# A change to a kernel

A Trainium2 kernel in raw Bass. Each change is traced through the code before it is run; then its result is given, and at the end why.

## The inputs

From the reference program:

~~~python
D_MODEL = 1024
BATCH = 1
SEQ = 1024
DEPTH = 2
ROPE_THETA = 10000.0
NORM_EPS = 1e-6
Q_BLOCK = 128
DIFF_HEADS = 4
DIFF_HEAD_DIM = 64
DIFF_QK_WIDTH = DIFF_HEADS * 2 * DIFF_HEAD_DIM
DIFF_WIDTH = DIFF_HEADS * 2 * DIFF_HEAD_DIM
DIFF_SUBLN_EPS = 1e-5
MLA_HEADS = 4
MLA_NOPE_DIM = 64
MLA_ROPE_DIM = 32
MLA_V_DIM = 64
MLA_Q_RANK = 256
MLA_KV_RANK = 128
MLA_WIDTH = MLA_HEADS * MLA_V_DIM
RET_HEADS = 4
RET_QK_DIM = 64
RET_V_DIM = 64
RET_CHUNK = 128
RET_QK_WIDTH = RET_HEADS * RET_QK_DIM
RET_WIDTH = RET_HEADS * RET_V_DIM
RET_GN_EPS = 1e-6
MIX_WIDTH = DIFF_WIDTH + MLA_WIDTH + RET_WIDTH
IN_SIZES = (DIFF_QK_WIDTH, DIFF_QK_WIDTH, DIFF_WIDTH,
            MLA_Q_RANK, MLA_KV_RANK, MLA_ROPE_DIM,
            RET_QK_WIDTH, RET_QK_WIDTH, RET_WIDTH, RET_WIDTH)
IN_COLS = sum(IN_SIZES)
FFN_HIDDEN = -(-8 * D_MODEL // (3 * 256)) * 256
kernel_name = "hybrid_diff_mla_retention_block"
_drawn_inputs = setup_inputs
def setup_inputs(seed: int = 0) -> dict:
    key = jax.random.key(seed)
    ks = jax.random.split(key, 24)
    f32 = jnp.float32
    L = DEPTH
    def dense(k, shape, fan_in):
        return jax.random.normal(k, shape, f32) * (fan_in ** -0.5)
    def gain(k, shape):
        return 1.0 + 0.01 * jax.random.normal(k, shape, f32)
    x = jax.random.normal(ks[0], (BATCH, SEQ, D_MODEL), f32)
    positions = (jnp.arange(SEQ, dtype=jnp.int32)[None, :]
                 + jax.random.randint(ks[1], (BATCH, 1), 0, 1024, dtype=jnp.int32))
    return {
        "x": x,
        "positions": positions,
        "attn_norm": gain(ks[2], (L, D_MODEL)),
        "w_in": dense(ks[3], (L, D_MODEL, IN_COLS), D_MODEL),
        "diff_lam_q1": 0.1 * jax.random.normal(ks[4], (L, DIFF_HEAD_DIM), f32),
        "diff_lam_k1": 0.1 * jax.random.normal(ks[5], (L, DIFF_HEAD_DIM), f32),
        "diff_lam_q2": 0.1 * jax.random.normal(ks[6], (L, DIFF_HEAD_DIM), f32),
        "diff_lam_k2": 0.1 * jax.random.normal(ks[7], (L, DIFF_HEAD_DIM), f32),
        "diff_subln": gain(ks[8], (L, 2 * DIFF_HEAD_DIM)),
        "mla_q_norm": gain(ks[9], (L, MLA_Q_RANK)),
        "mla_w_uq": dense(ks[10], (L, MLA_Q_RANK, MLA_HEADS * (MLA_NOPE_DIM + MLA_ROPE_DIM)), MLA_Q_RANK),
        "mla_kv_norm": gain(ks[11], (L, MLA_KV_RANK)),
        "mla_w_ukv": dense(ks[12], (L, MLA_KV_RANK, MLA_HEADS * (MLA_NOPE_DIM + MLA_V_DIM)), MLA_KV_RANK),
        "ret_gn_w": gain(ks[13], (L, RET_WIDTH)),
        "ret_gn_b": 0.01 * jax.random.normal(ks[14], (L, RET_WIDTH), f32),
        "w_out": dense(ks[15], (L, MIX_WIDTH, D_MODEL), MIX_WIDTH),
        "ffn_norm": gain(ks[16], (L, D_MODEL)),
        "w_gate": dense(ks[17], (L, D_MODEL, FFN_HIDDEN), D_MODEL),
        "w_up": dense(ks[18], (L, D_MODEL, FFN_HIDDEN), D_MODEL),
        "w_down": dense(ks[19], (L, FFN_HIDDEN, D_MODEL), FFN_HIDDEN),
        "final_norm": gain(ks[20], (D_MODEL,)),
    }
def setup_inputs(seed=0):
    import zlib
    import numpy as np
    out = dict(_drawn_inputs(seed))
    spreads = {}
    factors = {'attn_norm': 3.706,
     'diff_subln': 7.842,
     'mla_q_norm': 8.0,
     'mla_kv_norm': 8.0,
     'ret_gn_w': 8.0,
     'ret_gn_b': 8.0,
     'ffn_norm': 6.233,
     'final_norm': 5.914}
    for name, (base, spread) in spreads.items():
        noise = np.random.default_rng([zlib.crc32(name.encode()), seed]).standard_normal(out[name].shape)
        drawn = base * np.exp(spread * noise) if base else spread * noise
        out[name] = jnp.asarray(drawn.astype(out[name].dtype))
    for name, factor in factors.items():
        out[name] = (out[name] * factor).astype(out[name].dtype)
    return out
~~~

## The kernel

This version passes the check below. Parts that the changes do not touch are left out, as marked.

~~~python
import math
from contextlib import ExitStack
import numpy as np
import concourse.bass as bass
from concourse import mybir
F32 = mybir.dt.float32
F32R = mybir.dt.float32r
I32 = mybir.dt.int32
ALU = mybir.AluOpType
ACT = mybir.ActivationFunctionType
AX_X = mybir.AxisListType.X
P = 128
# ... lines 13 to 15 left out
T = SEQ // P
KD = D // P
DESC = range(T - 1, -1, -1)
DIFF_HEADS, DIFF_DIM = 4, 64
MLA_HEADS, NOPE, ROPE, MLA_V = 4, 64, 32, 64
MLA_QK = NOPE + ROPE
Q_RANK, KV_RANK = 256, 128
RET_HEADS, RET_DIM = 4, 64
RET_PAIRS = RET_HEADS // 2
# ... lines 25 to 29 left out
RET_W = RET_HEADS * RET_DIM
# ... lines 31 to 33 left out
COL_RET = COL_MLA + MLA_COLS
# ... lines 35 to 40 left out
CH_DIFF, CH_MLA, CH_UKV, CH_RET, CH_OUT, CHUNKS = 0, 4, 5, 6, 8, 10
Z_MLA, Z_RET, Z_UNITS = 4 * T, 5 * T, 7 * T
ROPE_RET = 4 * T
ATT_UNITS = DIFF_HEADS * T + MLA_HEADS * T
def groups_of_four(t):
    return (t + 4) // 4
PT_RINGS = sum(groups_of_four(t) for t in range(T))
RING = 2 * KD + 4 * (T + PT_RINGS) + (T + 4 * (T + PT_RINGS)) + 2 * T + 2 * 2 * KD
PARTS = 4
# ... lines 50 to 54 left out
def diff_rings():
    ring, after = 2 * KD, {}
    for a in DIFF_STEPS:
# ... lines 58 to 63 left out
        for u in diff_transposes(a)[len(early):]:
            ring += 1
            after[u] = ring
# ... lines 67 to 73 stand in the diff
    s_exp=2 * DIFF_HEADS * T + MLA_HEADS * T,
    inv_sum=ATT_UNITS, lam_ratio=DIFF_HEADS * T, p_ready=DIFF_HEADS * T, pv_done=ATT_UNITS, o_free=ATT_UNITS,
    o_sq=DIFF_HEADS * T, o_ms=3 * DIFF_HEADS * T, o_rr=DIFF_HEADS * T, o_out=ATT_UNITS,
# ... lines 77 to 83 stand in the diff
    fg_in0=32 * GROUPS, fg_in1=32 * GROUPS, fd_in=16 * GROUPS, f_hi=3 * GROUPS, f_lo=3 * GROUPS,
    gu_done=4 * GROUPS, f_silu=4 * GROUPS, f_mul=4 * GROUPS, f_ahi=4 * GROUPS, f_act=4 * GROUPS,
# ... lines 86 to 112 left out
def hybrid_block_kernel(nc, x, positions, attn_norm, w_in, diff_lam_q1, diff_lam_k1, diff_lam_q2, diff_lam_k2,
# ... lines 114 to 121 left out
    KB = 1024
    HT, WSLOT, XREG, EREG, MREG, CREG = 0, 64 * KB, 128 * KB, 160 * KB, 176 * KB, 200 * KB
    def sb(name, shape, dt, at):
        return nc.alloc_sbuf_tensor_at(name, shape, dt, offset=base + at)
    ht_hi = sb("ht_hi", [P, KD, SEQ], F32R, HT)
    ht_lo = sb("ht_lo", [P, KD, SEQ], F32R, HT + 32 * KB)
    def weight(name, shape, at):
        size = 4 * int(np.prod(shape[1:]))
        return (sb(name + "_hi", shape, F32R, at), sb(name + "_lo", shape, F32R, at + size),
                sb(name + "_raw", shape, F32, at + size))
    slots = [WSLOT, WSLOT + 32 * KB]
    w_diff = [weight(f"w_diff{i}", [P, KD, 3 * P], slots[i]) for i in range(2)]
# ... lines 134 to 140 stand in the diff
    X = sb("X", [P, T, D], F32, XREG)
    mixed_rows = sb("mixed_rows", [P, T, D], F32, XREG)
# ... lines 143 to 150 left out
    m_v = sb("m_v", [P, T, MLA_HEADS, 2, MLA_V], F32R, XREG + 16 * KB)
# ... lines 152 to 155 left out
    mpt_hi = [pt_hi, sb("mpt_hi1", [P, T, P], F32R, slots[1])]
    mpt_lo = [pt_lo, sb("mpt_lo1", [P, T, P], F32R, slots[1] + 4 * KB)]
    rope_a = [sb(f"rope_a{i}", [P, 4, 2, 32], F32, MREG + (8 + i) * KB) for i in range(2)]
    rope_b = [sb(f"rope_b{i}", [P, 4, 2, 32], F32, MREG + (10 + i) * KB) for i in range(2)]
# ... lines 160 to 166 stand in the diff
    cn = sb("cn", [P, 3, P], F32, EREG)
    ct_hi = sb("ct_hi", [P, 3, P], F32R, EREG + 1536)
# ... lines 169 to 176 left out
    gn_b = sb("gn_b", [P, RET_W], F32, EREG + 3 * KB)
    rt_hi = [sb(f"rt_hi{i}", [P, 3, P], F32R, EREG + 4 * KB + 1536 * i) for i in range(2)]
# ... lines 179 to 199 stand in the diff
    act_lo = sb("act_lo", [P, GM, SEQ], F32R, EREG + 8 * KB)
    f_gate = [sb(f"f_gate{i}", [P, 512], F32, MREG + 2 * i * KB) for i in range(2)]
# ... lines 202 to 231 left out
    xz = small(2, 4)
    cd = small(2)
    lam_const = small(2)
    m_mx = [keep(f"m_mx{i}", [P, MLA_V]) for i in range(2)]
# ... lines 236 to 247 left out
    inv_sum = small(4, 2)
# ... lines 249 to 256 left out
    bn = small(2, 2, 6)
# ... lines 258 to 266 left out
    with ctx:
        ctx.enter_context(nc.allow_non_contiguous_dma(reason="columns of gains and positions, a few KB"))
        banks = ctx.enter_context(nc.psum_tensor("banks", [P, 8, 512], F32))
        S = {name: ctx.enter_context(nc.semaphore(name)) for name in PER}
# ... lines 271 to 273 left out
        SCORE = [banks[:, 0:2, :].rearrange("p b n -> p (b n)"), banks[:, 2:4, :].rearrange("p b n -> p (b n)")]
        Z_BANK, O_BANK = 4, 7
# ... lines 276 to 279 left out
        RET_INNER, RET_STATE, RET_OUT = (0, 1), 7, (2, 3)
        def tokens(t, n=1):
            return slice(t * P, (t + n) * P)
        def tile_of(unit):
            return T - 1 - unit % T
        DIFF_UNITS = DIFF_HEADS * T
        qk_ring = diff_rings()
# ... lines 287 to 294 stand in the diff
            sp.dma_start(consts[:], const_dram).then_inc(S["const_in"], 16)
            sp.dma_start(ident[:], const_dram[:, C_IDENT:C_IDENT + P]).then_inc(S["const_in"], 16)
            sp.dma_start(xz[:], const_dram[:, C_XZ:C_XZ + 8]).then_inc(S["const_in"], 16)
# ... lines 298 to 302 left out
            with sp.Fori(0, DEPTH) as L:
# ... lines 304 to 311 left out
                def load_columns(chunk, w, starts, width):
# ... lines 313 to 323 stand in the diff
                sp.wait_ge(S["gu_done"], L * PER["gu_done"] + GU_CREDIT)
                load_diff(0)
                sp.wait_ge(S["fd_done"], L * PER["fd_done"] + D_CREDIT)
# ... lines 327 to 352 left out
                sp.wait_ge(S["z_done"], L * PER["z_done"] + Z_MLA + T)
                load_ret(0)
                for h in range(MLA_HEADS):
# ... lines 356 to 372 stand in the diff
                    arrives(X[:, 4 * half:4 * half + 4, :], x_dram.rearrange("(t p) d -> p t d", p=P)[:, 4 * half:4 * half + 4, :],
# ... lines 374 to 399 left out
        def _(pe):
# ... lines 401 to 404 left out
            def products(bank, pairs, first=True, last=True):
                mm = None
                for i, (lhsT, rhs) in enumerate(pairs):
                    mm = pe.matmul(bank, lhsT, rhs, start=first and i == 0, stop=last and i == len(pairs) - 1)
                return mm
            def split(a, b):
                return [(a[0], b[0]), (a[0], b[1]), (a[1], b[0])]
            with pe.Fori(0, DEPTH) as L:
# ... lines 413 to 432 left out
                def project(u, t, chunk, w, n, parts=(0, 1)):
                    if 0 in parts:
                        pe.wait_ge(S["w_hi"], L * PER["w_hi"] + PARTS * (chunk + 1))
                        pe.wait_ge(S["w_lo"], L * PER["w_lo"] + chunk + 1)
                        if u == Z_MLA:
                            pe.wait_ge(S["o_free"], L * PER["o_free"] + DIFF_UNITS)
                        if T < u <= Z_MLA or u >= Z_MLA + T:
                            pe.wait_ge(S["z_free"], L * PER["z_free"] + u)
                        elif u >= 2:
                            pe.wait_ge(S["z_free"], L * PER["z_free"] + u - 1)
                    bank = banks[:, z_bank(u), 0:n]
                    for part in parts:
                        pairs = [pair for k in range(part * KD // 2, (part + 1) * KD // 2) for pair in
                                 split((ht_hi[:, k, tokens(t)], ht_lo[:, k, tokens(t)]), (w[0][:, k, :], w[1][:, k, :]))]
                        mm = products(bank, pairs, first=part == 0, last=part == 1)
                    if 1 in parts:
                        mm.then_inc(S["z_done"], 1)
# ... lines 450 to 477 left out
                def weighted(bank, hi, lo, v, width):
                    for kb, v_kb in enumerate(v):
                        pe.matmul(bank[:, 0:2 * width], hi[:, kb, :], v_kb.rearrange("p c d -> p (c d)"), start=kb == 0, stop=False)
                        mm = pe.matmul(bank[:, 0:width], lo[:, kb, :], v_kb[:, 0, :], start=False, stop=kb == len(v) - 1)
                    mm.then_inc(S["pv_done"], 1)
# ... lines 483 to 566 left out
                def mla_probs(a):
                    if 0 <= a < MLA_UNITS:
                        pe.wait_ge(S["s_exp"], L * PER["s_exp"] + 2 * DIFF_UNITS + a + 1)
                        transpose_probs(mexpo[a % 2], tile_of(a))
                        mp_ring[a] = ring[0]
                def mla_output(a):
# ... lines 573 to 583 stand in the diff
                    if u >= 1:
# ... lines 585 to 587 left out
                    if u >= 1:
# ... lines 589 to 600 stand in the diff
                def ret_transpose(p, t):
                    n = p * T + t
                    pe.wait_ge(S["r_xz"], L * PER["r_xz"] + n + 1)
# ... lines 604 to 610 left out
                def ret_inner(p, t):
# ... lines 612 to 615 left out
                    hi, lo = rt_hi[n % 2], rt_lo[n % 2]
                    for j in range(2):
                        at_ = slice(64 * j, 64 * j + 64)
                        mm = products(banks[:, RET_INNER[j], 0:P], split((hi[at_, 1, :], lo[at_, 1, :]), (hi[at_, 0, :], lo[at_, 0, :])))
                    mm.then_inc(S["ri_done"], 1)
                    if t < T - 1:
# ... lines 622 to 661 stand in the diff
                ring_empty()
# ... lines 663 to 669 stand in the diff
                    for t in range(T):
# ... lines 671 to 673 left out
                        pairs = [pair for k in range(KD) for pair in
# ... lines 675 to 710 left out
        def _(act):
# ... lines 712 to 718 left out
            with act.Fori(0, DEPTH) as L:
                ring = [0]
                def round_ring():
                    ring[0] += 1
# ... lines 723 to 729 stand in the diff
                    act.wait_ge(S[ready], L * PER[ready] + n)
# ... lines 731 to 734 left out
                def high_rows(gain):
                    for half in range(2):
                        for k in range(KD):
                            r = round_ring()
                            act.activation(ht_hi[:, k, tokens(4 * half, 4)], banks[:, NORM_BANKS[r % 4], :], ACT.Copy,
                                           scale=gain[:, k:k + 1] if gain is not None else 1.0).then_inc(S["tr_hi"], 1)
                def weights(chunk, parts=range(PARTS)):
                    if chunk < CH_MLA:
                        w, n = w_diff[chunk % 2], 3 * (chunk // 2 + 1)
                    elif chunk == CH_MLA:
                        w, n = w_mla, 7
                    elif chunk == CH_UKV:
# ... lines 747 to 755 stand in the diff
                weights(0)
# ... lines 757 to 863 left out
                for a in MLA_STEPS:
                    if 0 <= a - 1 < MLA_UNITS:
                        high_probs(DIFF_UNITS + a - 1, tile_of(a - 1), mpt_hi[(a - 1) % 2], 1)
                    if a + T < MLA_UNITS:
# ... lines 868 to 885 stand in the diff
                        act.wait_ge(S["ri_done"], L * PER["ri_done"] + n - 1)
# ... lines 887 to 898 left out
                def ret_inner(n):
# ... lines 900 to 902 left out
                    act.activation(r_at_hi[:], r_at[:], ACT.Copy).then_inc(S["r_athi"], 1)
# ... lines 904 to 910 stand in the diff
                    if 1 <= n <= RET_UNITS:
                        ret_high_k(n - 1)
# ... lines 913 to 922 stand in the diff
                    act.wait_ge(S[f"fg_in{m}"], L * PER[f"fg_in{m}"] + 32)
                    act.activation(w_gu[m][0][:], w_gu[m][2][:], ACT.Copy).then_inc(S["f_hi"], 1)
# ... lines 925 to 948 left out
        def _(dve):
# ... lines 950 to 975 left out
            with dve.Fori(0, DEPTH) as L:
# ... lines 977 to 1017 left out
                def rotate(z, a, b, t):
                    dve.tensor_tensor(a[:].rearrange("p v s d -> p (v s) d"), z.rearrange("p (v d) -> p v d", d=32),
                                      cos_d[:, t, :].unsqueeze(1).to_broadcast([P, 8, 32]), ALU.mult)
                    return dve.tensor_tensor(b[:], z.rearrange("p (v s d) -> p v s d", v=4, s=2)[:, :, ::-1, :],
                                             sin_d[:, t].unsqueeze(1).to_broadcast([P, 4, 2, 32]), ALU.mult)
# ... lines 1023 to 1029 left out
                    rotate(bank[:, 0:2 * P], rope_a[u % 2], rope_b[u % 2], tile_of(u)).then_inc(S["rope_ab"], 1)
# ... lines 1031 to 1072 left out
                def take_output(dst, bank, width):
                    dve.tensor_reduce(dst, bank[:, 0:2 * width].rearrange("p (c d) -> p d c", c=2), AX_X, ALU.add).then_inc(S["o_free"], 1)
# ... lines 1075 to 1133 left out
                def mla_sum(a):
                    if 0 <= a < MLA_UNITS:
                        dve.wait_ge(S["s_exp"], L * PER["s_exp"] + 2 * DIFF_UNITS + a + 1)
                        if a >= 4:
                            dve.wait_ge(S["o_out"], L * PER["o_out"] + DIFF_UNITS + a - 3)
                        dve.reciprocal(inv_sum[:, a % 4, 0:1], exp_sum[:, a % 2, 0:1]).then_inc(S["inv_sum"], 1)
                def mla_take(a):
# ... lines 1141 to 1147 stand in the diff
                    if u < T:
                        mla_latents(u)
# ... lines 1150 to 1155 stand in the diff
                        low_probs(tile_of(a - 1), mpt_hi[(a - 1) % 2], mpt_lo[(a - 1) % 2])
                    if a + T < MLA_UNITS:
# ... lines 1158 to 1174 stand in the diff
                    r = low_ring()
                    dve.tensor_tensor(rt_lo[n % 2][:].rearrange("p b n -> p (b n)"), banks[:, TR_BANKS[r % 2], 0:3 * P],
                                      rt_hi[n % 2][:].rearrange("p b n -> p (b n)").bitcast(F32), ALU.subtract).then_inc(S["tr_free"], 1)
                def ret_inner(n):
# ... lines 1179 to 1184 left out
                    dve.tensor_tensor(r_at[:].rearrange("p (j n) -> p j n", j=2), banks[:, 0:2, 0:P], decay[:, p, :].rearrange("p (j n) -> p j n", j=2), ALU.mult).then_inc(S["r_at"], 1)
                    if n % T < T - 1:
# ... lines 1187 to 1191 left out
                        if n % T == 0:
                            st = dve.tensor_copy(r_st[:], banks[:, RET_STATE, 0:P])
                        else:
                            st = dve.scalar_tensor_tensor(r_st[:], r_st[:], cd[:, p:p + 1], banks[:, RET_STATE, 0:P], ALU.mult, ALU.add)
                        st.then_inc(S["r_st"], 1)
# ... lines 1197 to 1204 stand in the diff
                    for j in range(2):
                        st = dve.bn_aggr(mv[:, b, j, :], bn[:, b, j, :])
                    st.then_inc(S["r_mv"], 1)
                def ret_normed(n):
                    b = n % 2
                    dve.wait_ge(S["r_rstd"], L * PER["r_rstd"] + n + 1)
# ... lines 1211 to 1217 stand in the diff
                    if 2 <= n < RET_UNITS + 2:
                        ret_inner(n - 2)
# ... lines 1220 to 1265 left out
        def _(pool):
# ... lines 1267 to 1270 left out
            with pool.Fori(0, DEPTH) as L:
# ... lines 1272 to 1282 left out
                def weights(chunk, parts=range(PARTS)):
                    if chunk == CH_UKV:
                        pool.wait_ge(S["w_hi"], L * PER["w_hi"] + PARTS * (chunk + 1))
                        pool.tensor_tensor(w_uq[1][:], w_uq[2][:], w_uq[0][:].bitcast(F32), ALU.subtract)
# ... lines 1287 to 1293 stand in the diff
                        k = slice(i * step, (i + 1) * step)
                        st = pool.tensor_tensor(w[1][:, k, :], w[2][:, k, :], w[0][:, k, :].bitcast(F32), ALU.subtract)
                        if i == PARTS - 1:
                            st.then_inc(S["w_lo"], 1)
                weights(0)
                inverse_roots(0)
                def rotation(n, a, b, dst, copies):
                    pool.wait_ge(S["rope_ab"], L * PER["rope_ab"] + n + 1)
                    a, b = (x[:].rearrange("p v s d -> p v (s d)").unsqueeze(2).to_broadcast([P, 4, copies, 64]) for x in (a, b))
                    return pool.tensor_tensor(dst[:] if copies > 1 else dst[:].unsqueeze(2), a, b, ALU.add)
# ... lines 1304 to 1325 left out
                    pool.tensor_tensor(d_mx[a % 2][:], d_mx[a % 2][:], subln[:], ALU.mult).then_inc(S["o_out"], 1)
# ... lines 1327 to 1336 left out
                        pool.tensor_scalar(w_ukv[2][:], w_ukv[2][:], kv_gain[:], None, ALU.mult).then_inc(S["w_gain"], 1)
# ... lines 1338 to 1361 left out
                for s in range(T + 1):
                    if s < T:
# ... lines 1364 to 1390 stand in the diff
                    pool.tensor_tensor(rk_lo[b][:], r_xzt[b][:, 2:4, :].rearrange("p a d -> p (a d)"), rk_hi[b][:].bitcast(F32), ALU.subtract)\
                        .then_inc(S["r_kzlo"], 1)
                def ret_inner(n):
                    pool.wait_ge(S["r_athi"], L * PER["r_athi"] + n + 1)
                    pool.tensor_tensor(r_at_lo[:], r_at[:], r_at_hi[:].bitcast(F32), ALU.subtract).then_inc(S["r_atlo"], 1)
                    if n % T < T - 1:
# ... lines 1397 to 1403 stand in the diff
                    pool.sem_inc(S["passed"], 1)
                    pool.tensor_scalar(r_ms[:, b, :], mv[:, b, :, 1], GN_EPS, None, ALU.add).then_inc(S["r_ms"], 1)
                    pool.wait_ge(S["r_ms"], L * PER["r_ms"] + n + 1)
                    inverse_root(r_rs[:, b, :], r_ms[:, b, :]).then_inc(S["r_rstd"], 1)
                def ret_finish(n):
# ... lines 1409 to 1415 left out
                    pool.tensor_tensor(r_mx[b][:], r_mx[b][:], gn_b[:, cols], ALU.add).then_inc(S["r_gb"], 1)
# ... lines 1417 to 1423 stand in the diff
                    if 1 <= n <= RET_UNITS:
# ... lines 1425 to 1438 stand in the diff
                    pool.tensor_tensor(w_gu[m][1][:], w_gu[m][2][:], w_gu[m][0][:].bitcast(F32), ALU.subtract).then_inc(S["f_lo"], 1)
# ... lines 1440 to 1456 left out
def kernel(**inputs):
# ... lines 1458 to 1463 left out
    for name in _INS:
        a = _np.ascontiguousarray(inputs[name])
        arrays[f"in_{name}_dram"] = a
        args.append(nc.dram_tensor(f"in_{name}_dram", a.shape, _mybir.dt.from_np(a.dtype), kind="ExternalInput").ap())
# ... lines 1468 to 1474 left out
~~~

## The check

Each version is built for the chip and then run in the instruction-level simulator with its race detector on. The run must end, and the outputs must be finite and agree with the reference within bounds. A version can fail by a data race, a semaphore race, a deadlock, NaN or inf, wrong values, a read of memory that it has not written, or a refusal by the build. The simulator fills memory that was never written with NaN and refuses most reads of bytes that still belong to an earlier tile.

## Change 1, to the kernel above

~~~diff
--- before.py
+++ after.py
@@ -67,7 +67,7 @@
     return after
 PER = dict(
     params_in=16 * 8, ret_in=16 * 3, x_saved=16, x_back0=16, x_back1=16, mix_in=16,
-    w_in0=16 * (3 + 3 + 1 + 4 + 1), w_in1=16 * (3 + 3 + 4 + 4 + 1), w_gain=1, w_hi=PARTS * CHUNKS, w_lo=CHUNKS,
+    w_in0=16 * (3 + 3 + 1 + 4 + 4 + 1), w_in1=16 * (3 + 3 + 4 + 1), w_gain=1, w_hi=PARTS * CHUNKS, w_lo=CHUNKS,
     lam=5, n_sq=2 * T, n_ms=4, n_rstd=4, n_xn=2 * T, tr_done=RING, tr_hi=RING, tr_free=RING,
     z_done=Z_UNITS, z_free=Z_UNITS, rope_ab=6 * T, rope_sum=6 * T, v_hi=6 * T,
     s_done=2 * DIFF_HEADS * T + MLA_HEADS * T, s_max=2 * DIFF_HEADS * T + MLA_HEADS * T,
@@ -77,7 +77,7 @@
     mix_out0=8 * ATT_UNITS, mix_out1=8 * ATT_UNITS,
     m_sq=T, m_sq2=T, m_ms=2 * T, m_rstd=T, m_kab=T, m_krope=T, u_done=T, m_nope=T, m_vhi=T, m_qab=T, u_free=T,
     m_qrope=T,
-    r_xz=2 * T, r_kzhi=2 * T, r_kzlo=2 * T, ri_done=2 * T, r_at=2 * T, r_athi=2 * T, r_atlo=2 * T,
+    r_vlo=2 * T, r_take=2 * T, r_xz=2 * T, r_kzhi=2 * T, r_kzlo=2 * T, ri_done=2 * T, r_at=2 * T, r_athi=2 * T, r_atlo=2 * T,
     ro_done=2 * T, rs_done=2 * (T - 1), r_st=2 * (T - 1), r_sthi=2 * (T - 1), r_stlo=2 * (T - 1),
     r_bn=2 * T, r_mv=2 * T, r_ms=2 * T, r_rstd=2 * T, r_on=2 * T, r_gw=2 * T, r_gb=2 * T, r_mx=2 * T,
     out_done=2 * T, out_add=2 * T,
@@ -134,7 +134,7 @@
     w_mla = weight("w_mla", [P, KD, MLA_COLS], slots[0])
     w_uq = weight("w_uq", [P, Q_RANK // P, MLA_HEADS * MLA_QK], slots[1])
     w_ukv = weight("w_ukv", [P, MLA_HEADS * (NOPE + MLA_V)], slots[1] + 8 * KB)
-    w_ret = [weight(f"w_ret{i}", [P, KD, 4 * P], slots[i]) for i in range(2)]
+    w_ret = weight("w_ret", [P, KD, 4 * P], slots[0])
     w_o = [weight(f"w_o{i}", [P, KD, 512], slots[i]) for i in range(2)]
     w_gu = [weight(f"w_gu{m}", [P, 2, KD, P], slots[0] + 16 * KB * m) for m in range(2)]
     w_dn = weight("w_dn", [P, GM, D], slots[1])
@@ -160,7 +160,7 @@
     qk_rot = [sb(f"qk_rot{i}", [P, 4, 2, 64], F32, MREG + (12 + 2 * i) * KB) for i in range(2)]
     d_mx = [sb(f"d_mx{i}", [P, P], F32, MREG + 16 * KB + 512 * i) for i in range(2)]
     d_sum = [sb(f"d_sum{i}", [P, P], F32, MREG + 22 * KB + 512 * i) for i in range(2)]
-    m_sum = [sb(f"m_sum{i}", [P, MLA_V], F32, slots[1] + 16 * KB + 256 * i) for i in range(2)]
+    m_sum = [sb(f"m_sum{i}", [P, MLA_V], F32, slots[1] + 8 * KB + 256 * i) for i in range(2)]
     square_out = sb("square_out", [P, P], F32, MREG + 17 * KB)
     m_q = sb("m_q", [P, T, MLA_HEADS, MLA_QK], F32, MREG)
     m_k = sb("m_k", [P, T, MLA_HEADS, MLA_QK], F32, MREG + 12 * KB)
@@ -179,21 +179,22 @@
     rt_lo = [sb(f"rt_lo{i}", [P, 3, P], F32R, EREG + 7 * KB + 1536 * i) for i in range(2)]
     rk_hi = [sb(f"rk_hi{i}", [P, P], F32R, EREG + 10 * KB + 512 * i) for i in range(2)]
     rk_lo = [sb(f"rk_lo{i}", [P, P], F32R, EREG + 11 * KB + 512 * i) for i in range(2)]
-    rv_hi = [sb(f"rv_hi{i}", [P, P], F32R, EREG + 12 * KB + 512 * i) for i in range(3)]
-    rv_lo = [sb(f"rv_lo{i}", [P, P], F32R, EREG + 12 * KB + 1536 + 512 * i) for i in range(3)]
-    r_ab = [(sb(f"r_a{i}", [P, 4, 2, 32], F32, MREG + 2 * i * KB),
-             sb(f"r_b{i}", [P, 4, 2, 32], F32, MREG + (2 * i + 1) * KB)) for i in range(2)]
-    r_rot = [sb(f"r_rot{i}", [P, 4, 64], F32, MREG + (4 + i) * KB) for i in range(2)]
-    r_xzt = [sb(f"r_xzt{i}", [P, 4, 64], F32, MREG + (6 + i) * KB) for i in range(2)]
-    r_at = sb("r_at", [P, 2 * P], F32, MREG + 8 * KB)
-    r_at_hi = sb("r_at_hi", [P, 2 * P], F32R, MREG + 9 * KB)
-    r_at_lo = sb("r_at_lo", [P, 2 * P], F32R, MREG + 10 * KB)
-    r_st = sb("r_st", [P, P], F32, MREG + 11 * KB)
-    r_st_hi = [sb(f"r_st_hi{i}", [P, P], F32R, MREG + 12 * KB + 512 * i) for i in range(2)]
-    r_st_lo = [sb(f"r_st_lo{i}", [P, P], F32R, MREG + 13 * KB + 512 * i) for i in range(2)]
-    r_gate = [sb(f"r_gate{i}", [P, P], F32, MREG + 14 * KB + 512 * i) for i in range(3)]
-    r_norm = [sb(f"r_norm{i}", [P, P], F32, MREG + 16 * KB + 512 * i) for i in range(2)]
-    r_mx = [sb(f"r_mx{i}", [P, P], F32, MREG + 17 * KB + 512 * i) for i in range(2)]
+    rv = [sb(f"rv{i}", [P, 2, 2, RET_DIM], F32R, EREG + (12 + i) * KB) for i in range(3)]
+    r_z = [sb(f"r_z{n}", [P, 4 * P], F32, slots[1] + (16 + 2 * n) * KB if n < T else
+              slots[1] + (10 + 2 * (n - T)) * KB if n < T + 3 else MREG + 2 * (n - T - 3) * KB) for n in range(2 * T)]
+    r_ab = [(sb(f"r_a{i}", [P, 4, 2, 32], F32, HT + 2 * i * KB),
+             sb(f"r_b{i}", [P, 4, 2, 32], F32, HT + (2 * i + 1) * KB)) for i in range(2)]
+    r_rot = [sb(f"r_rot{i}", [P, 4, 64], F32, HT + (4 + i) * KB) for i in range(2)]
+    r_xzt = [sb(f"r_xzt{i}", [P, 4, 64], F32, HT + (6 + i) * KB) for i in range(2)]
+    r_at = sb("r_at", [P, 2 * P], F32, MREG + 10 * KB)
+    r_at_hi = sb("r_at_hi", [P, 2 * P], F32R, MREG + 11 * KB)
+    r_at_lo = sb("r_at_lo", [P, 2 * P], F32R, MREG + 12 * KB)
+    r_st = sb("r_st", [P, P], F32, MREG + 13 * KB)
+    r_sum = [sb(f"r_sum{i}", [P, 2, RET_DIM], F32, MREG + 13 * KB + 512 + 512 * i) for i in range(2)]
+    r_st2 = [sb(f"r_st2{i}", [P, 2, P], F32R, MREG + (15 + i) * KB) for i in range(2)]
+    r_gate = [sb(f"r_gate{i}", [P, P], F32, MREG + 17 * KB + 512 * i) for i in range(3)]
+    r_norm = [sb(f"r_norm{i}", [P, P], F32, MREG + 19 * KB + 512 * i) for i in range(2)]
+    r_mx = [sb(f"r_mx{i}", [P, P], F32, MREG + 20 * KB + 512 * i) for i in range(2)]
     rows, rows1 = sb("rows", [P, 4, D], F32, MREG), sb("rows1", [P, 4, D], F32, EREG)
     row_square = sb("row_square", [P, D], F32, MREG + 16 * KB)
     act_hi = sb("act_hi", [P, GM, SEQ], F32R, EREG)
@@ -287,8 +288,10 @@
         MLA_UNITS = MLA_HEADS * T
         MLA_STEPS = range(-T, MLA_UNITS + 3)
         RET_UNITS = RET_PAIRS * T
-        def o_bank(a):
-            return (Z_BANK, O_BANK)[a % 2]
+        ret_unit_at = {(5 if n < T else 13) + n: n for n in range(RET_UNITS)}
+        ROUND_RET = (0, 17)
+        def slot(chunk):
+            return 0 if chunk == CH_RET + 1 else chunk % 2
         block = ctx.enter_context(nc.Block())
         @block.sync
         def _(sp):
@@ -313,11 +316,11 @@
                     src = w_in[L].rearrange("(k p) n -> p k n", p=P)
                     for i, start in enumerate(starts):
                         arrives(w[:, :, i * width:(i + 1) * width], src[:, :, start:start + width],
-                                f"w_in{chunk % 2}")
+                                f"w_in{slot(chunk)}")
                 def load_diff(h):
                     load_columns(h, w_diff[h % 2][2], [c + h * P for c in (COL_DQ, COL_DK, COL_DV)], P)
                 def load_ret(p):
-                    load_columns(CH_RET + p, w_ret[p][2], [COL_RET + i * RET_W + p * P for i in range(4)], P)
+                    load_columns(CH_RET + p, w_ret[2], [COL_RET + i * RET_W + p * P for i in range(4)], P)
                 def load_out(c):
                     arrives(w_o[c][2][:], w_out[L].rearrange("(k p) n -> p k n", p=P)[:, :, c * 512:(c + 1) * 512],
                             f"w_in{c}")
@@ -356,17 +359,23 @@
                     for t in DESC:
                         a = DIFF_HEADS * T + h * T + (T - 1 - t)
                         store_mixed("o_out", a + 1, t, MIX_MLA + h * MLA_V, MLA_V, m_mx[a % 2][:], a)
+                        if h * T + T - 1 - t == 9:
+                            sp.wait_ge(S["z_done"], L * PER["z_done"] + Z_RET + T)
+                            load_ret(1)
+                        if h * T + T - 1 - t == 25:
+                            sp.wait_ge(S["z_done"], L * PER["z_done"] + Z_UNITS)
+                            load_out(0)
                 sp.wait_ge(S["pv_done"], L * PER["pv_done"] + ATT_UNITS)
-                load_ret(1)
                 arrives(decay[:], decay_dram.rearrange("p (a n) -> p a n", a=RET_PAIRS), "ret_in")
                 arrives(gn_w[:], ret_gn_w[L].partition_broadcast(P), "ret_in")
                 arrives(gn_b[:], ret_gn_b[L].partition_broadcast(P), "ret_in")
                 sp.wait_ge(S["mix_out0"], L * PER["mix_out0"] + PER["mix_out0"])
                 sp.wait_ge(S["mix_out1"], L * PER["mix_out1"] + PER["mix_out1"])
                 arrives(mixed_rows[:, :, 0:MIX_RET], mixed_dram.rearrange("(t p) d -> p t d", p=P)[:, :, 0:MIX_RET], "mix_in")
-                for p in range(RET_PAIRS):
-                    sp.wait_ge(S["z_done"], L * PER["z_done"] + Z_RET + (p + 1) * T)
-                    load_out(p)
+                sp.wait_ge(S["v_hi"], L * PER["v_hi"] + ROPE_RET + T + 3)
+                sp.wait_ge(S["r_vlo"], L * PER["r_vlo"] + T + 3)
+                sp.wait_ge(S["rope_ab"], L * PER["rope_ab"] + ROPE_RET + T + 3)
+                load_out(1)
                 sp.wait_ge(S["x_saved"], L * PER["x_saved"] + 16)
                 for half in range(2):
                     sp.wait_ge(S["tr_done"], L * PER["tr_done"] + RING - 2 * 2 * KD + (half + 1) * KD)
@@ -573,11 +582,11 @@
                     if not 0 <= a < MLA_UNITS:
                         return
                     h, t = a // T, tile_of(a)
-                    pe.wait_ge(S["o_free"], L * PER["o_free"] + DIFF_UNITS + a - 1)
+                    pe.wait_ge(S["o_free"], L * PER["o_free"] + DIFF_UNITS + a)
                     if mp_ring[a] > freed[0]:
                         pe.wait_ge(S["tr_free"], L * PER["tr_free"] + mp_ring[a])
                         freed[0] = mp_ring[a]
-                    weighted(banks[:, o_bank(a), :], mpt_hi[a % 2], mpt_lo[a % 2], [m_v[:, kb, h] for kb in range(t + 1)], MLA_V)
+                    weighted(banks[:, O_BANK, :], mpt_hi[a % 2], mpt_lo[a % 2], [m_v[:, kb, h] for kb in range(t + 1)], MLA_V)
                 for u in range(T + 1):
                     if u < T:
                         mla_latents(u, 0)
@@ -589,12 +598,18 @@
                         mla_up(u - 1)
                 pe.wait_ge(S["u_free"], L * PER["u_free"] + T)
                 pe.wait_ge(S["m_nope"], L * PER["m_nope"] + T)
+                def ret_project(a, part):
+                    if a in ret_unit_at:
+                        n = ret_unit_at[a]
+                        project(Z_RET + n, n % T, CH_RET + n // T, w_ret, 4 * P, (part,))
                 for a in MLA_STEPS:
                     if 0 <= a < MLA_UNITS and a % T:
                         mla_scores(a)
+                    ret_project(a, 0)
                     mla_probs(a - 1)
                     if a + T < MLA_UNITS:
                         mla_transpose(a + T)
+                    ret_project(a, 1)
                     mla_output(a - 2)
                     if 0 <= a < MLA_UNITS and a % T == 0:
                         mla_scores(a)
@@ -622,40 +637,37 @@
                         n_s = p * (T - 1) + t
                         pe.wait_ge(S["r_kzhi"], L * PER["r_kzhi"] + n + 1)
                         pe.wait_ge(S["r_kzlo"], L * PER["r_kzlo"] + n + 1)
-                        pe.wait_ge(S["z_free"], L * PER["z_free"] + Z_RET + n + 1)
+                        pe.wait_ge(S["r_vlo"], L * PER["r_vlo"] + n + 1)
                         if n_s >= 1:
                             pe.wait_ge(S["r_st"], L * PER["r_st"] + n_s)
-                        products(banks[:, RET_STATE, 0:P], split((rk_hi[n % 2][:], rk_lo[n % 2][:]), (rv_hi[n % 3][:], rv_lo[n % 3][:])))\
+                        products(banks[:, RET_STATE, 0:P], split((rk_hi[n % 2][:], rk_lo[n % 2][:]), (rv[n % 3][:, :, 0, :], rv[n % 3][:, :, 1, :])))\
                             .then_inc(S["rs_done"], 1)
                 def ret_output(p, t):
                     n = p * T + t
                     pe.wait_ge(S["r_athi"], L * PER["r_athi"] + n + 1)
                     pe.wait_ge(S["r_atlo"], L * PER["r_atlo"] + n + 1)
-                    pe.wait_ge(S["z_free"], L * PER["z_free"] + Z_RET + n + 1)
+                    pe.wait_ge(S["r_vlo"], L * PER["r_vlo"] + n + 1)
                     if n >= 1:
-                        pe.wait_ge(S["r_on"], L * PER["r_on"] + n)
+                        pe.wait_ge(S["r_take"], L * PER["r_take"] + n)
                     if t >= 1:
                         pe.wait_ge(S["r_sthi"], L * PER["r_sthi"] + p * (T - 1) + t)
                         pe.wait_ge(S["r_stlo"], L * PER["r_stlo"] + p * (T - 1) + t)
                     for j in range(2):
                         at_ = slice(64 * j, 64 * j + 64)
-                        pairs = split((r_at_hi[:, tokens(j)], r_at_lo[:, tokens(j)]), (rv_hi[n % 3][:, at_], rv_lo[n % 3][:, at_]))
+                        operands = [(r_at_hi[:, tokens(j)], r_at_lo[:, tokens(j)], rv[n % 3][:, j])]
                         if t >= 1:
-                            pairs += split((rt_hi[n % 2][at_, 2, :], rt_lo[n % 2][at_, 2, :]),
-                                           (r_st_hi[(t - 1) % 2][at_, at_], r_st_lo[(t - 1) % 2][at_, at_]))
-                        mm = products(banks[:, RET_OUT[j], 0:64], pairs)
+                            operands.append((rt_hi[n % 2][at_, 2, :], rt_lo[n % 2][at_, 2, :], r_st2[(t - 1) % 2][at_, :, at_]))
+                        for i, (hi, lo, sides) in enumerate(operands):
+                            pe.matmul(banks[:, RET_OUT[j], 0:P].rearrange("p (c d) -> p c d", c=2), hi, sides, start=i == 0, stop=False)
+                            mm = pe.matmul(banks[:, RET_OUT[j], 0:64], lo, sides[:, 0, :], start=False, stop=i == len(operands) - 1)
                     mm.then_inc(S["ro_done"], 1)
                 pe.wait_ge(S["s_exp"], L * PER["s_exp"] + PER["s_exp"])
                 pe.wait_ge(S["o_free"], L * PER["o_free"] + PER["o_free"])
-                for n in range(RET_UNITS + 2):
+                for n in range(1, RET_UNITS + 2):
                     if n >= 2:
                         ret_inner((n - 2) // T, (n - 2) % T)
-                    if n < RET_UNITS:
-                        project(Z_RET + n, n % T, CH_RET + n // T, w_ret[n // T], 512, (0,))
-                    if 1 <= n <= RET_UNITS:
+                    if n <= RET_UNITS:
                         ret_transpose((n - 1) // T, (n - 1) % T)
-                    if n < RET_UNITS:
-                        project(Z_RET + n, n % T, CH_RET + n // T, w_ret[n // T], 512, (1,))
                     if n >= 2:
                         ret_output((n - 2) // T, (n - 2) % T)
                 pe.wait_ge(S["z_free"], L * PER["z_free"] + Z_UNITS)
@@ -663,7 +675,7 @@
                 transpose_rows((mixed_rows[:, 0:4, :], mixed_rows[:, 4:8, :]),
                                ([("mix_in", 16), ("r_mx", T + 4)], [("r_mx", 2 * T)]))
                 ring_empty()
-                pe.wait_ge(S["r_on"], L * PER["r_on"] + 2 * T)
+                pe.wait_ge(S["r_take"], L * PER["r_take"] + 2 * T)
                 for c in range(2):
                     pe.wait_ge(S["w_hi"], L * PER["w_hi"] + CH_OUT + c + 1)
                     pe.wait_ge(S["w_lo"], L * PER["w_lo"] + CH_OUT + c + 1)
@@ -723,7 +735,7 @@
                     act.wait_ge(S["tr_done"], L * PER["tr_done"] + ring[0])
                     return ring[0] - 1
                 def round_weights(chunk, n_in, parts, whole=PARTS):
-                    act.wait_ge(S[f"w_in{chunk % 2}"], L * PER[f"w_in{chunk % 2}"] + n_in)
+                    act.wait_ge(S[f"w_in{slot(chunk)}"], L * PER[f"w_in{slot(chunk)}"] + n_in)
                     for hi, raw in parts:
                         act.activation(hi, raw, ACT.Copy).then_inc(S["w_hi"], PARTS // whole)
                 def square_rows(norm, t, ready, n):
@@ -747,9 +759,9 @@
                         act.wait_ge(S["w_gain"], L * PER["w_gain"] + 1)
                         return round_weights(chunk, 16 * 10, [(w_uq[0][:], w_uq[2][:]), (w_ukv[0][:], w_ukv[2][:])], 2)
                     elif chunk < CH_OUT:
-                        w, n = w_ret[chunk % 2], (11, 14)[chunk % 2]
+                        w, n = w_ret, (11, 15)[chunk % 2]
                     else:
-                        w, n = w_o[chunk % 2], (12, 15)[chunk % 2]
+                        w, n = w_o[chunk % 2], (16, 11)[chunk % 2]
                     step = KD // PARTS
                     round_weights(chunk, 16 * n, [(w[0][:, i * step:(i + 1) * step, :], w[2][:, i * step:(i + 1) * step, :])
                                                   for i in parts])
@@ -868,18 +880,31 @@
                         mla_qk(a + T)
                     if 0 <= a < MLA_UNITS:
                         exponentials(2 * DIFF_UNITS + a, mexpo[a % 2][:, 0:(tile_of(a) + 1) * P], a, 0, tile_of(a))
-                    if T <= a < T + PARTS:
-                        weights(CH_RET, [a - T])
+                    if a in ret_unit_at:
+                        n = ret_unit_at[a]
+                        act.wait_ge(S["z_done"], L * PER["z_done"] + Z_RET + n + 1)
+                        act.activation(r_z[n][:], banks[:, Z_BANK, :], ACT.Copy).then_inc(S["z_free"], 1)
+                    for p in range(RET_PAIRS):
+                        if 0 <= a - ROUND_RET[p] < PARTS:
+                            weights(CH_RET + p, [a - ROUND_RET[p]])
                 def ret_gate_and_v(n):
-                    act.wait_ge(S["z_done"], L * PER["z_done"] + Z_RET + n + 1)
-                    bank = banks[:, Z_BANK, :]
-                    if n == 0:
-                        act.wait_ge(S["pv_done"], L * PER["pv_done"] + ATT_UNITS)
                     if n >= 3:
                         act.wait_ge(S["r_mx"], L * PER["r_mx"] + n - 2)
                         act.wait_ge(S["ro_done"], L * PER["ro_done"] + n - 2)
-                    act.activation(r_gate[n % 3][:], bank[:, 3 * P:4 * P], ACT.Silu)
-                    act.activation(rv_hi[n % 3][:], bank[:, 2 * P:3 * P], ACT.Copy).then_inc(S["v_hi"], 1)
+                    if n == 0:
+                        act.wait_ge(S["pv_done"], L * PER["pv_done"] + ATT_UNITS)
+                        act.wait_ge(S["z_free"], L * PER["z_free"] + Z_UNITS)
+                    act.activation(rv[n % 3][:, :, 0, :], r_z[n][:, 2 * P:3 * P].rearrange("p (j d) -> p j d", j=2), ACT.Copy).then_inc(S["v_hi"], 1)
+                    act.activation(r_gate[n % 3][:], r_z[n][:, 3 * P:4 * P], ACT.Silu)
+                def ret_scaled(n):
+                    act.wait_ge(S["rope_sum"], L * PER["rope_sum"] + ROPE_RET + n + 1)
+                    if n >= 2:
+                        act.wait_ge(S["tr_done"], L * PER["tr_done"] + ret_ring + n - 1)
+                        act.wait_ge(S["r_kzlo"], L * PER["r_kzlo"] + n - 1)
+                    for i in range(4):
+                        st = act.activation(r_xzt[n % 2][:, i, :], r_rot[n % 2][:, i, :], ACT.Copy, scale=xz[:, n // T, i:i + 1])
+                    st.then_inc(S["r_xz"], 1)
+                ret_ring = RING - 2 * 2 * KD - 2 * T
                 def ret_high_k(n):
                     act.wait_ge(S["r_xz"], L * PER["r_xz"] + n + 1)
                     if n >= 2:
@@ -904,7 +929,7 @@
                     if n % T < T - 1:
                         i = rs_count(n)
                         act.wait_ge(S["r_st"], L * PER["r_st"] + i + 1)
-                        act.activation(r_st_hi[n % T % 2][:], r_st[:], ACT.Copy).then_inc(S["r_sthi"], 1)
+                        act.activation(r_st2[n % T % 2][:, 0, :], r_st[:], ACT.Copy).then_inc(S["r_sthi"], 1)
                 for n in range(RET_UNITS + 2):
                     if n >= 2:
                         ret_inner(n - 2)
@@ -913,10 +938,9 @@
                         ret_high(n - 1)
                     if n < RET_UNITS:
                         ret_gate_and_v(n)
+                        ret_scaled(n)
                     if 2 <= n < 2 + PARTS:
-                        weights(CH_RET + 1, [n - 2])
-                    if T + 2 <= n < T + 2 + PARTS:
-                        weights(CH_OUT, [n - T - 2])
+                        weights(CH_OUT, [n - 2])
                 weights(CH_OUT + 1)
                 high_rows(None)
                 for m in range(GM):
@@ -1141,7 +1165,7 @@
                     if 0 <= a < MLA_UNITS:
                         dve.wait_ge(S["pv_done"], L * PER["pv_done"] + DIFF_UNITS + a + 1)
                         dve.wait_ge(S["o_out"], L * PER["o_out"] + DIFF_UNITS + a - 1)
-                        take_output(m_sum[a % 2][:], banks[:, o_bank(a), :], MLA_V)
+                        take_output(m_sum[a % 2][:], banks[:, O_BANK, :], MLA_V)
                 for u in range(T + 1):
                     if u >= 1:
                         mla_low_latents()
@@ -1150,6 +1174,7 @@
                     if u >= 1:
                         mla_up(u - 1)
                 for a in MLA_STEPS:
+                    mla_take(a - 3)
                     if 0 <= a < MLA_UNITS and a % T:
                         negated_max(2 * DIFF_UNITS + a, a, 0, tile_of(a))
                     if 0 <= a - 1 < MLA_UNITS:
@@ -1158,17 +1183,22 @@
                         mla_low(a + T)
                     if 0 <= a < MLA_UNITS and a % T == 0:
                         negated_max(2 * DIFF_UNITS + a, a, 0, tile_of(a))
-                    mla_take(a - 3)
                     mla_sum(a - 1)
                 def ret_rotate(n):
-                    t = n % T
-                    dve.wait_ge(S["v_hi"], L * PER["v_hi"] + ROPE_RET + n + 1)
-                    bank = banks[:, Z_BANK, :]
+                    if n == 0:
+                        dve.wait_ge(S["z_free"], L * PER["z_free"] + Z_UNITS)
                     if n >= 2:
                         dve.wait_ge(S["rope_sum"], L * PER["rope_sum"] + ROPE_RET + n - 1)
-                    rotate(bank[:, 0:2 * P], r_ab[n % 2][0], r_ab[n % 2][1], t).then_inc(S["rope_ab"], 1)
-                    dve.tensor_tensor(rv_lo[n % 3][:], bank[:, 2 * P:3 * P], rv_hi[n % 3][:].bitcast(F32), ALU.subtract)\
-                        .then_inc(S["z_free"], 1)
+                    rotate(r_z[n][:, 0:2 * P], r_ab[n % 2][0], r_ab[n % 2][1], n % T).then_inc(S["rope_ab"], 1)
+                    dve.wait_ge(S["v_hi"], L * PER["v_hi"] + ROPE_RET + n + 1)
+                    dve.tensor_tensor(rv[n % 3][:, :, 1, :], r_z[n][:, 2 * P:3 * P].rearrange("p (j d) -> p j d", j=2),
+                                      rv[n % 3][:, :, 0, :].bitcast(F32), ALU.subtract).then_inc(S["r_vlo"], 1)
+                    if n >= 2:
+                        dve.wait_ge(S["tr_done"], L * PER["tr_done"] + ring[0])
+                        dve.wait_ge(S["r_xz"], L * PER["r_xz"] + n - 1)
+                    dve.wait_ge(S["rope_ab"], L * PER["rope_ab"] + ROPE_RET + n + 1)
+                    dve.tensor_tensor(r_rot[n % 2][:], r_ab[n % 2][0][:].rearrange("p v s d -> p v (s d)"),
+                                      r_ab[n % 2][1][:].rearrange("p v s d -> p v (s d)"), ALU.add).then_inc(S["rope_sum"], 1)
                 def rs_count(n):
                     return n - n // T
                 def ret_low(n):
@@ -1197,8 +1227,13 @@
                 def ret_moments(n):
                     b = n % 2
                     dve.wait_ge(S["ro_done"], L * PER["ro_done"] + n + 1)
+                    if n >= 2:
+                        dve.wait_ge(S["r_on"], L * PER["r_on"] + n - 1)
+                    dve.tensor_reduce(r_sum[b][:], banks[:, RET_OUT[0]:RET_OUT[1] + 1, 0:P].rearrange("p j (c d) -> p j d c", c=2),
+                                      AX_X, ALU.add).then_inc(S["r_take"], 1)
+                    dve.wait_ge(S["r_take"], L * PER["r_take"] + n + 1)
                     for j in range(2):
-                        st = dve.bn_stats(bn[:, b, j, :], banks[:, RET_OUT[j], 0:64])
+                        st = dve.bn_stats(bn[:, b, j, :], r_sum[b][:, j, :])
                     st.then_inc(S["r_bn"], 1)
                     dve.wait_ge(S["r_bn"], L * PER["r_bn"] + n + 1)
                     dve.sem_inc(S["passed"], 1)
@@ -1211,7 +1246,7 @@
                     if n >= 2:
                         dve.wait_ge(S["r_gw"], L * PER["r_gw"] + n - 1)
                     for j in range(2):
-                        st = dve.tensor_scalar(r_norm[b][:, 64 * j:64 * j + 64], banks[:, RET_OUT[j], 0:64],
+                        st = dve.tensor_scalar(r_norm[b][:, 64 * j:64 * j + 64], r_sum[b][:, j, :],
                                                mv[:, b, j, 0:1], r_rs[:, b, j:j + 1], ALU.subtract, ALU.mult)
                     st.then_inc(S["r_on"], 1)
                 for n in range(RET_UNITS + 3):
@@ -1287,7 +1322,7 @@
                         pool.tensor_tensor(w_ukv[1][:], w_ukv[2][:], w_ukv[0][:].bitcast(F32), ALU.subtract).then_inc(S["w_lo"], 1)
                         return
                     w = (w_diff[chunk % 2] if chunk < CH_MLA else w_mla if chunk == CH_MLA else
-                         w_ret[chunk % 2] if chunk < CH_OUT else w_o[chunk % 2])
+                         w_ret if chunk < CH_OUT else w_o[chunk % 2])
                     step = KD // PARTS
                     for i in parts:
                         pool.wait_ge(S["w_hi"], L * PER["w_hi"] + PARTS * chunk + i + 1)
@@ -1364,27 +1399,19 @@
                         mla_roots(T - 1 - s)
                     if s >= 1:
                         mla_q_rotation(T - s)
-                for a in range(MLA_UNITS):
-                    pool.wait_ge(S["inv_sum"], L * PER["inv_sum"] + DIFF_UNITS + a + 1)
-                    pool.wait_ge(S[f"mix_out{a % 2}"], L * PER[f"mix_out{a % 2}"] + 16 * ((DIFF_UNITS + a) // 2))
-                    pool.wait_ge(S["o_free"], L * PER["o_free"] + DIFF_UNITS + a + 1)
-                    pool.tensor_tensor(m_mx[a % 2][:], m_sum[a % 2][:], inv_sum[:, a % 4, 0:1].to_broadcast([P, MLA_V]), ALU.mult)\
-                        .then_inc(S["o_out"], 1)
-                    if T <= a < T + PARTS:
-                        weights(CH_RET, [a - T])
+                for step in range(MLA_UNITS + 3):
+                    a = step - 3
+                    if a >= 0:
+                        pool.wait_ge(S["inv_sum"], L * PER["inv_sum"] + DIFF_UNITS + a + 1)
+                        pool.wait_ge(S[f"mix_out{a % 2}"], L * PER[f"mix_out{a % 2}"] + 16 * ((DIFF_UNITS + a) // 2))
+                        pool.wait_ge(S["o_free"], L * PER["o_free"] + DIFF_UNITS + a + 1)
+                        pool.tensor_tensor(m_mx[a % 2][:], m_sum[a % 2][:], inv_sum[:, a % 4, 0:1].to_broadcast([P, MLA_V]), ALU.mult)\
+                            .then_inc(S["o_out"], 1)
+                    for p in range(RET_PAIRS):
+                        if 0 <= step - ROUND_RET[p] < PARTS:
+                            weights(CH_RET + p, [step - ROUND_RET[p]])
                 def rs_count(n):
                     return n - n // T
-                def ret_scaled(n):
-                    b = n % 2
-                    if n == 0:
-                        pool.wait_ge(S["pv_done"], L * PER["pv_done"] + ATT_UNITS)
-                    if n >= 2:
-                        pool.wait_ge(S["tr_done"], L * PER["tr_done"] + ret_ring + n - 1)
-                        pool.wait_ge(S["r_kzhi"], L * PER["r_kzhi"] + n - 1)
-                    rotation(ROPE_RET + n, r_ab[b][0], r_ab[b][1], r_rot[b], 1).then_inc(S["rope_sum"], 1)
-                    pool.wait_ge(S["rope_sum"], L * PER["rope_sum"] + ROPE_RET + n + 1)
-                    pool.tensor_tensor(r_xzt[b][:], r_rot[b][:], xz[:, n // T, :].unsqueeze(2).to_broadcast([P, 4, 64]), ALU.mult)\
-                        .then_inc(S["r_xz"], 1)
                 def ret_low_k(n):
                     b = n % 2
                     pool.wait_ge(S["r_kzhi"], L * PER["r_kzhi"] + n + 1)
@@ -1397,7 +1424,7 @@
                         i = rs_count(n)
                         pool.wait_ge(S["r_sthi"], L * PER["r_sthi"] + i + 1)
                         b = n % T % 2
-                        pool.tensor_tensor(r_st_lo[b][:], r_st[:], r_st_hi[b][:].bitcast(F32), ALU.subtract).then_inc(S["r_stlo"], 1)
+                        pool.tensor_tensor(r_st2[b][:, 1, :], r_st[:], r_st2[b][:, 0, :].bitcast(F32), ALU.subtract).then_inc(S["r_stlo"], 1)
                 def ret_root(n):
                     b = n % 2
                     pool.wait_ge(S["r_mv"], L * PER["r_mv"] + n + 1)
@@ -1417,7 +1444,6 @@
                     pool.wait_ge(S["r_gb"], L * PER["r_gb"] + n + 1)
                     pool.tensor_tensor(mixed_rows[:, n % T, MIX_RET + p * P:MIX_RET + (p + 1) * P], r_mx[b][:], r_gate[n % 3][:], ALU.mult)\
                         .then_inc(S["r_mx"], 1)
-                ret_ring = RING - 2 * 2 * KD - 2 * T
                 for n in range(RET_UNITS + 3):
                     if 2 <= n < RET_UNITS + 2:
                         ret_inner(n - 2)
@@ -1425,14 +1451,10 @@
                         ret_low_k(n - 1)
                     if n >= 3:
                         ret_finish(n - 3)
-                    if n < RET_UNITS:
-                        ret_scaled(n)
                     if 2 <= n < RET_UNITS + 2:
                         ret_root(n - 2)
                     if 2 <= n < 2 + PARTS:
-                        weights(CH_RET + 1, [n - 2])
-                    if T + 2 <= n < T + 2 + PARTS:
-                        weights(CH_OUT, [n - T - 2])
+                        weights(CH_OUT, [n - 2])
                 weights(CH_OUT + 1)
                 for m in range(GM):
                     pool.wait_ge(S["f_hi"], L * PER["f_hi"] + m + 1)
~~~

### Trace

1. Hunks in order.
- PER: w_in0 gains four loads, w_in1 loses four; r_vlo and r_take are new.
- Buffers: one w_ret in slots[0]; m_sum at slots[1]+8 KB; rv merges hi and lo; 16 r_z buffers; r_ab, r_rot, r_xzt move to HT; r_sum and r_st2 are new; the rest of MREG shifts.
- SP: load_ret(1) after unit 9, load_out(0) after unit 25, load_out(1) after r_z reads.
- PE: MLA output only in O_BANK; retention projections inside MLA steps; 128-column retention output.
- ACT: copies Z_BANK to r_z, scales r_xzt, rounds the weights earlier.
- DVE: adds the rotation, writes v low, sums the output halves; mla_take goes first.
- Pool: loses ret_scaled, shifts weights to steps.

2. Load counts. Slot 0: diff 3, 6, MLA 7, ret0 11, ret1 15, out0 16. The waits are (11, 15) and 16; PER gives 3+3+1+4+4+1 = 16. Slot 1: 3, 6, ukv 10, out1 11; PER gives 11. `slot(7)` is 0. Can ret1 increments satisfy the wait for 11? They follow `z_done ... Z_RET + T`, which needs chunk 6 rounded, so no.

3. w_ret is [128,8,512] fp32, 16 KB: hi at 0..16, raw/lo at 16..32 of slots[0]. ret1 overwrites lo after z_done 48, when PE has finished unit 7. ACT rounds chunk 7 at steps 17..20; PE first needs it at a=21 and waits `w_lo ... chunk + 1`. load_out(0) waits Z_UNITS. Each reuse is ordered. Chunk 6 is now rounded at steps 0..3; w_mla hi was last read for z_done Z_MLA+T, which precedes load_ret(0). The placement of pt_hi and several MLA buffers is left out.

4. r_z space. n=0..7: slots[1]+16..32 KB. n=8..10: slots[1]+10..16 KB. n=11..15: MREG+0..10 KB. w_uq covers 0..6 KB, w_ukv 8..12 KB, mpt 0..8 KB, m_sum 8..8.5 KB. w_ukv is last read by mla_up, before the first pv_done of MLA and before step 21. m_q is MREG+0..12 KB: is it live when n=11 is written? n=11 is at step 13+11=24; the last mla_transpose is a+8=31, at a=23. PE matmuls complete in order, and ACT waits z_done for unit 11, so the read is over.

5. Z_BANK traffic. First trip a=5, u=40: PE waits z_free 40, part 0 and part 1, then z_done 41; ACT copies and raises z_free to 41. At a=6, u=41 waits 41. The last is a=28, u=55. `weighted(banks[:, O_BANK, :]` no longer touches bank 4. With one output bank, unit a waits o_free DIFF+a, hence take(a-1). At DVE step 10, take(7) waits PE output(7) at PE step 9, which needs low_probs(7) from DVE step 8 and take(6) from step 9. No cycle. At a=8 scores come after project; ACT's exponentials(8) needs those, while PE does not need an ACT copy of step 8 to issue them.

6. SP stalls. At unit 9 SP waits z_done 48, PE step 12. Pool can still finish units 10 and 11: unit 11 needs mix_out1 at 16*21, and odd units through 32+9 supply 21. PE at step 12 needs take(9) at most, needing o_out for unit 7. At unit 25 SP waits for step 28; Pool may reach unit 27, and PE up to part 1 of step 28 needs unit 25's output at most. Neither stalls. Pool step 17 waits for ACT step 17, whose dependencies stop at DVE take(14), already served by Pool.

7. Retention working buffers in HT. DVE waits `z_free ... Z_UNITS` at n=0 before writing r_ab, so all ht reads are done. After `rotate`, it waits its own rope_ab before the add. Rewriting r_rot[n%2] needs both readers of n-2: ACT, closed by r_xz n-1, and the PE transpose, closed by `tr_done ... ring[0]`. Where ret_low sits beside ret_rotate is left out, but either order gives at least base+n-1. r_xzt[n%2] is rewritten after tr_done ret_ring+n-1 and r_kzlo n-1; its ACT reader is covered by that r_kzlo wait, since Pool's low_k(n-2) waited for r_kzhi n-1. At n=15, is Pool's read of r_xzt[1] at HT+7 KB closed before high_rows writes there? That is k=1, half 1, whose transpose waits r_mx 16, and Pool finishes low_k(15) earlier.

8. rv. ACT writes the hi half after ro_done n-2 (readers of n-3), DVE the lo half after v_hi n+1; PE waits r_vlo. Buffers end at EREG+15 KB. The Silu now follows the v_hi increment: does Pool see r_gate? ACT is strict FIFO, so r_xz n+1 implies the Silu; transpose, ro_done and r_on follow, before ret_finish(n). Closed by `st.then_inc(S["r_xz"], 1)`.

9. PSUM output. hi times [v_hi | v_lo] fills 128 columns with start; lo times v_hi adds into 0:64; the state operand repeats without start. Each j has its own bank (2, 3), so the zero region from the first start harms nothing. The DVE sum over c gives all three products. PE waits r_take n, and r_sum[b] waits r_on n-1, produced by normed(n-2); bn_stats waits r_take. The final wait moves to r_take 2T, consistent since r_norm now reads SBUF.

10. r_st2: at n=8 buffer 0 is rewritten; its last reader is ret_output(7), which PE runs before ret_inner(8) and rs_done. Pool's lo half follows r_sthi. MREG: r_at* 10..13, r_st 13..13.5, r_sum ..14.5, r_st2 15..17, gate 17..18.5, norm 19..20, mx 20..21 KB. No overlap.

11. Operand shapes. The state product has a [128,128] bank output and a moving operand `rv[n % 3][:, :, 0, :]` of [128,2,64]. Element counts agree (128); whether the builder demands equal ranks is not stated by the Trainium skill. ACT's per-partition scale `xz[:, n // T, i:i + 1]` is [P,1], legal. The DVE reduce has one PSUM input.

12. load_out(1) writes slots[1]+16..32 KB, r_z 0..7, after v_hi, r_vlo and rope_ab of unit 10. ACT's Silu(7) is complete by FIFO. ACT's rounding into r_z 8..10 comes after its wait for tr_done of transpose(10), which PE issued after r_xz 11 and so after Silu(10); DVE's reads are covered by the SP waits and w_in1.

13. Ret loop progress. ACT gate(n) waits r_mx n-2 and ro_done n-2, as DVE's old rotate also depended on through v_hi. New edges: scaled(n) on rotate(n), and rotate(n) on scaled(n-2); both point backwards. Pool's CH_OUT part waits on ACT after scaled(n), with finish(n-3) already issued.

14. Weighing: no ordering or numeric fault was found in printed lines. The riskiest access is r_z[11] over m_q in MREG, closed by the z_done wait following PE's last transpose at step 23. What remains is the rank mismatch in the state matmul and the unseen placements. The forecast is a pass.

Verdict before the run: it passes the check (chance of passing: 80 in 100).

### Result

The version passed the check.

## Why change 1 passed

A near version deadlocked:

~~~text
DeadlockException: Deadlock detected!
simulate(): machine quiescent with 7 timeline(s) still parked — deadlock:
  Core 0: PL waits for DVE, DVE waits for ACT, ACT waits for PE, PE waits for PL.
  The program has branches, so an instruction said to be still to come may never run.
  Core 0: PL is stuck at I-14454 (TensorTensor, kernel.py:1406): o_free (Sem131) is 35 and must be >= 36. DVE I-10328 (TensorReduce, kernel.py:1098) adds 1 on each pass of its loop, and DVE is stuck in that loop at I-11745; 63 more instructions would add to it.
[cut]
~~~

From that version to this one:

~~~diff
--- before.py
+++ after.py
@@ -1400,13 +1400,15 @@
                     if s >= 1:
                         mla_q_rotation(T - s)
-                for a in range(MLA_UNITS):
-                    pool.wait_ge(S["inv_sum"], L * PER["inv_sum"] + DIFF_UNITS + a + 1)
-                    pool.wait_ge(S[f"mix_out{a % 2}"], L * PER[f"mix_out{a % 2}"] + 16 * ((DIFF_UNITS + a) // 2))
-                    pool.wait_ge(S["o_free"], L * PER["o_free"] + DIFF_UNITS + a + 1)
-                    pool.tensor_tensor(m_mx[a % 2][:], m_sum[a % 2][:], inv_sum[:, a % 4, 0:1].to_broadcast([P, MLA_V]), ALU.mult)\
-                        .then_inc(S["o_out"], 1)
+                for step in range(MLA_UNITS + 3):
+                    a = step - 3
+                    if a >= 0:
+                        pool.wait_ge(S["inv_sum"], L * PER["inv_sum"] + DIFF_UNITS + a + 1)
+                        pool.wait_ge(S[f"mix_out{a % 2}"], L * PER[f"mix_out{a % 2}"] + 16 * ((DIFF_UNITS + a) // 2))
+                        pool.wait_ge(S["o_free"], L * PER["o_free"] + DIFF_UNITS + a + 1)
+                        pool.tensor_tensor(m_mx[a % 2][:], m_sum[a % 2][:], inv_sum[:, a % 4, 0:1].to_broadcast([P, MLA_V]), ALU.mult)\
+                            .then_inc(S["o_out"], 1)
                     for p in range(RET_PAIRS):
-                        if 0 <= a - ROUND_RET[p] < PARTS:
-                            weights(CH_RET + p, [a - ROUND_RET[p]])
+                        if 0 <= step - ROUND_RET[p] < PARTS:
+                            weights(CH_RET + p, [step - ROUND_RET[p]])
                 def rs_count(n):
                     return n - n // T
~~~

The deciding place is the first retention projection. At step 5 `ret_project(a, 0)` stands before `mla_probs(a - 1)`, and `project` waits for `w_lo` of CH_RET, which Pool raises only after its fourth part.

In the near version Pool issued that part after the multiply of unit 3, whose wait on o_free is 32 + 3 + 1 = 36. The message shows 35, so takes 0 to 2 were done. PE issues output 3 at the end of step 5, behind the projection, so take 3 could not come. DVE waited for ACT and ACT for PE, likely over the probabilities of unit 4; PE waited for Pool and Pool for DVE.

`a = step - 3` breaks the cycle. Part 3 now follows only unit 0, which needs output 0 from PE step 2. For the second pair the last part, at step 20, follows unit 17, whose output PE issues at step 19, before the projection at step 21. In the near order it would have followed unit 20, whose output comes at step 22 (not run: the first stall came earlier).

The deciding rule comes from the code and the message: an in-order stream must not wait for a product whose producer first waits for work later in that stream.

On a chip. No chip run of this version is shown, and a pass in the simulator leaves that open.

The trace in hindsight. The forecast was right. The trace got near the deciding place in step 6, with "Pool step 17 waits for ACT step 17"; it never followed PE's wait on `w_lo` at step 5 back through Pool's fourth part to unit 0, so the riskiest wait was left unclosed. Step 14 named r_z[11] over m_q instead, a reuse correctly closed by PE order and z_done. Steps 3, 7 and 13 leaned partly on left-out lines. The pass settles step 11's doubt about ranks in the builder and the simulator, and no fault from the unseen placements was reported in that run.

To carry over. When a projection is moved into a pipelined loop, count for its first trip which iteration of each helper engine produces the last weight part, and check that the waits ahead of that part need nothing the consuming engine issues after the projection.
